# A change to a kernel

A Trainium2 kernel in Tile. Each change is traced through the code before it is run; then its result is given, and at the end why.

## The inputs

From the reference program:

~~~python
D_MODEL = 1024
BATCH = 1
SEQ = 256
DEPTH = 2
CTX_LEN = 256
GRID_W = 64
HEAD_DIM = 64
N_Q_HEADS = 4
N_KV_HEADS = 2
Q_PER_KV = N_Q_HEADS // N_KV_HEADS
Q_W = N_Q_HEADS * HEAD_DIM
KV_W = N_KV_HEADS * HEAD_DIM
FOURIER_GROUPS = 4
FOURIER_GROUP_W = 64
F_W = FOURIER_GROUPS * FOURIER_GROUP_W
N_BRANCH = 4
BRANCH_W = 256
IN_W = 3 * (Q_W + 2 * KV_W) + F_W + N_BRANCH * D_MODEL
Q_BLOCK = 128
WINDOW = 128
NA_KH_MAX = 8
NA_KW = 16
ROPE_THETA = 10000.0
N_EXPERTS = 16
EXPERT_FF = 1024
EC_CAPACITY = 2
N_MOD = 6
DN_ALPHA = (2 * DEPTH) ** 0.25
DN_BETA = (8 * DEPTH) ** -0.25
LN_EPS = 1e-6
RMS_EPS = 1e-6
NEG_INF = -1e30
kernel_name = "hybrid_gated_mixers_ec_moe_dit"
_drawn_inputs = setup_inputs
def setup_inputs(seed: int = 0) -> dict:
    key = jax.random.key(seed)
    ks = jax.random.split(key, 22)
    L, D, E, F = DEPTH, D_MODEL, N_EXPERTS, EXPERT_FF
    def nrm(k, shape, s):
        return jax.random.normal(k, shape, jnp.float32) * s
    return {
        "x": nrm(ks[0], (BATCH, SEQ, D), 1.0),
        "c": nrm(ks[1], (BATCH, D), 1.0),
        "ctx": nrm(ks[2], (BATCH, CTX_LEN, D), 1.0),
        "c_ctx": nrm(ks[3], (D,), 1.0),
        "w_mod": nrm(ks[4], (L, D, N_MOD * D), 0.5 * D ** -0.5),
        "b_mod": nrm(ks[5], (L, N_MOD * D), 0.02),
        "w_in": nrm(ks[6], (L, D, IN_W), D ** -0.5),
        "qk_gain": 1.0 + nrm(ks[7], (L, 2, HEAD_DIM), 0.1),
        "sink_logit": nrm(ks[8], (L, N_Q_HEADS), 0.5),
        "na_rpb": nrm(ks[9], (L, N_Q_HEADS, 2 * NA_KH_MAX - 1, 2 * NA_KW - 1), 0.5),
        "w_branch": nrm(ks[10], (L, N_BRANCH, BRANCH_W, D), DN_BETA * BRANCH_W ** -0.5),
        "w_out": nrm(ks[11], (L, D, D), DN_BETA * D ** -0.5),
        "ln1_g": 1.0 + nrm(ks[12], (L, D), 0.1),
        "ln1_b": nrm(ks[13], (L, D), 0.02),
        "w_router": nrm(ks[14], (L, D, E), D ** -0.5),
        "w_gate": nrm(ks[15], (L, E, D, F), D ** -0.5),
        "w_up": nrm(ks[16], (L, E, D, F), D ** -0.5),
        "w_down": nrm(ks[17], (L, E, F, D), DN_BETA * F ** -0.5),
        "ln2_g": 1.0 + nrm(ks[18], (L, D), 0.1),
        "ln2_b": nrm(ks[19], (L, D), 0.02),
    }
def setup_inputs(seed=0):
    import zlib
    import numpy as np
    out = dict(_drawn_inputs(seed))
    spreads = {}
    factors = {'ctx': 8.0,
     'c_ctx': 4.642,
     'b_mod': 8.0,
     'qk_gain': 8.0,
     'sink_logit': 171.72,
     'na_rpb': 8.0}
    for name, (base, spread) in spreads.items():
        noise = np.random.default_rng([zlib.crc32(name.encode()), seed]).standard_normal(out[name].shape)
        drawn = base * np.exp(spread * noise) if base else spread * noise
        out[name] = __import__('jax').numpy.asarray(drawn.astype(out[name].dtype))
    for name, factor in factors.items():
        out[name] = (out[name] * factor).astype(out[name].dtype)
    return out
~~~

## The kernel

This version passes the check below. Parts that the changes do not touch are left out, as marked.

~~~python
# ... lines 1 to 6 stand in the diff
from concourse._compat import with_exitstack
F32 = mybir.dt.float32
F32R = mybir.dt.float32r
AF = mybir.ActivationFunctionType
OP = mybir.AluOpType
AX = mybir.AxisListType.X
PSUM = bass.MemoryType.PSUM
D = 1024
S = 256
L = 2
NE = 16
# ... lines 18 to 24 left out
MIX = {"a": (0, 512), "f": (512, 256), "c": (768, 512), "d": (1280, 512)}
BR = {"a": 0, "f": 1, "c": 2, "d": 3}
# ... lines 27 to 33 left out
def constants():
# ... lines 35 to 42 left out
    ch = np.arange(64)
# ... lines 44 to 64 left out
    ok = (kc[None, :] >= c0[:128, None]) & (kc[None, :] < c0[:128, None] + 16)
# ... lines 66 to 75 left out
def trunk(ctx: ExitStack, tc: tile.TileContext, x, c, ctx_in, c_ctx, w_mod, b_mod, w_in, qk_gain,
# ... lines 77 to 79 left out
    V, A, G, T = nc.vector, nc.scalar, nc.gpsimd, nc.tensor
    ctx.enter_context(tc.manual_schedule(engines={mybir.EngineType.SP, mybir.EngineType.Pool}))
    one = ctx.enter_context(tc.tile_pool(name="one", bufs=1))
# ... lines 83 to 95 stand in the diff
        return pool.tile(shape, dt, name="st", tag="st", bufs=12)
    def ps_mm(shape=(128, 512)):
        return psum.tile(list(shape), F32, name="mm", tag="mm", bufs=4)
    def ps_t(shape=(128, 512)):
        return psum.tile(list(shape), F32, name="pt", tag="pt", bufs=2)
    def ps_s():
        return psum.tile([128, 2, 512], F32, name="ps", tag="ps", bufs=1)
    def bcast_row(ap, n):
        return bass.AP(tensor=ap.tensor, offset=ap.offset, ap=[[0, 128], [1, n]])
    idsel = one.tile([128, 144], F32, name="idsel")
# ... lines 106 to 113 stand in the diff
        return cst[:, a:b]
    cs_t = const("cs").rearrange("p (t n) -> p t n", t=2)
    cos_t = const("cos").rearrange("p (t n) -> p t n", t=2)
    sin_t = const("sin").rearrange("p (t n) -> p t n", t=2)
    win_t = const("win").rearrange("p (t n) -> p t n", t=2)
    ones = one.tile([128, 128], F32, name="ones")
# ... lines 120 to 125 left out
    for l in range(L):
        bT.append(one.tile([128, 48], F32, name=f"bT{l}"))
        modT.append(one.tile([128, 12, 4, 2], F32, name=f"modT{l}"))
        lnT.append(one.tile([128, 4, 8], F32, name=f"lnT{l}"))
    affp = one.tile([128, 2, 2, 32], F32, name="affp")
    V.memset(affp, 0.0)
    def load_bias(l):
        bsrc = t2([48, 128])
        G.dma_start(bsrc, b_mod[l].rearrange("(k p) -> k p", p=128))
        p = ps_t([128, 48])
        T.transpose(p, bsrc, ident[0:48, 0:48])
        V.tensor_copy(bT[l], p)
        lsrc = t2([32, 128])
        for n, v in enumerate((ln1_g, ln1_b, ln2_g, ln2_b)):
            G.dma_start(lsrc[8 * n:8 * n + 8], v[l].rearrange("(k p) -> k p", p=128))
        p = ps_t([128, 32])
        T.transpose(p, lsrc, ident[0:32, 0:32])
        V.tensor_copy(lnT[l].rearrange("p n k -> p (n k)"), p)
    def silu_c():
        e = t2([16, 128])
        A.activation(e, csrc, AF.Exp, scale=-1.0)
        V.tensor_scalar(e, e, 1.0, None, op0=OP.add)
# ... lines 148 to 152 left out
    RAW = {}
    def mod_raw(l, ch):
        out_ = []
        for hf in range(2):
            def go(t, hf=hf):
                nc.sync.dma_start(t, w_mod[l, hf * 512:hf * 512 + 512, ch * 512:ch * 512 + 512]
                                  .rearrange("(k p) n -> p k n", p=128))
            out_.append((("mod", l, ch, hf), [128, 4, 512], go))
        return out_
    mrows = {}
    def mod_mm(l, ch):
        p = ps_t()
        for r in range(2):
            for g in range(4):
                kt = 4 * r + g
                T.matmul(p[g * 32:g * 32 + 32, :], c_st[:, kt, :], RAW["mod", l, ch, r][:, g, :],
                         start=r == 0, stop=r == 1)
        m = t2([128, 512])
        mrows[l, ch] = m
        V.tensor_copy(m, p)
    def mod_tr(l, ch):
        p = ps_t([128, 4, 2])
        for g in range(4):
            T.matmul(p[:, g], mrows[l, ch][:, g * 128:g * 128 + 128], sel[:, 0:2], start=True, stop=True)
        mt = modT[l][:, ch]
        V.tensor_tensor(mt, p, bT[l][:, ch * 4:ch * 4 + 4].unsqueeze(2).to_broadcast([128, 4, 2]), op=OP.add)
        if ch in (2, 3, 8, 9):
            V.tensor_scalar(mt, mt, 1.0, None, op0=OP.add)
    AB = {}
    def affine(l, half):
        ab = one.tile([128, 2, 8, 2], F32, name=f"ab{l}{half}")
        sh, sc_ = (modT[l][:, 2 * m:2 * m + 2].rearrange("p c g j -> p (c g) j") for m in (3 * half, 3 * half + 1))
# ... lines 185 to 187 left out
        else:
            g_, b_ = (lnT[l][:, 0], lnT[l][:, 1]) if half else (lnT[l - 1][:, 2], lnT[l - 1][:, 3])
# ... lines 190 to 208 left out
    def in_raw(l, m):
        c0, n = MIX[m]
        res = []
        if m == "f":
            def go(t):
                nc.sync.dma_start(t, w_in[l, :, c0:c0 + n].rearrange("(k p) n -> p k n", p=128))
            return [(("in", l, m, 0), [128, 8, 256], go)]
        for hf in range(2):
            def go(t, hf=hf):
                nc.sync.dma_start(t, w_in[l, hf * 512:hf * 512 + 512, c0:c0 + n]
                                  .rearrange("(k p) n -> p k n", p=128))
            res.append((("in", l, m, hf), [128, 4, 512], go))
        return res
    def gate_raw(l, i, dp):
        c0 = GATE0 + i * D + dp * 256
        def go(t):
            nc.sync.dma_start(t, w_in[l, :, c0:c0 + 256].rearrange("(k p) n -> p k n", p=128))
        return (("gate", l, i, dp), [128, 8, 256], go)
    def wb_raw(l, i):
        def go(t):
            nc.sync.dma_start(t, w_branch[l, i].rearrange("(k p) n -> p k n", p=128))
        return (("wb", l, i), [128, 2, D], go)
    def wo_raw(l, n, hf):
        def go(t):
            nc.sync.dma_start(t, w_out[l, hf * 512:hf * 512 + 512, n * 512:n * 512 + 512]
                              .rearrange("(k p) n -> p k n", p=128))
        return (("wo", l, n, hf), [128, 4, 512], go)
    def ex_raw(l, e, kind, q):
        w = {"g": w_gate, "u": w_up, "d": w_down}[kind]
        def go(t):
            nc.sync.dma_start(t, w[l, e, q * 256:q * 256 + 256, :].rearrange("(k p) n -> p k n", p=128))
        return (("ex", l, e, kind, q), [128, 2, D], go)
# ... lines 241 to 247 stand in the diff
    events = []
# ... lines 249 to 262 stand in the diff
        NTOK = NT * 128
        hs = st_.get("h")
        loc = {}
        def ut_alloc():
            loc["uh"] = [w8([128, 4, 512], F32R) for _ in range(2)]
            loc["ul"] = [w8([128, 4, 512], F32R) for _ in range(2)]
        def ut(kt):
            hs_ = st_["h"]
            p = ps_t([128, 4, 128])
            for t in range(4):
                T.transpose(p[:, t], hs_[t][:, kt * 128:kt * 128 + 128], ident)
            u = t2([128, 512])
            V.tensor_scalar(u[:, 0:256], p[:, 0:2].rearrange("p t n -> p (t n)"), mod_a(l, 0, kt, 0),
                            mod_b(l, 0, kt, 0), op0=OP.mult, op1=OP.add)
            A.activation(u[:, 256:512], p[:, 2:4].rearrange("p t n -> p (t n)"), AF.Identity,
# ... lines 278 to 295 stand in the diff
            loc["snk"] = snk
            wr = one.tile([128, 8, 32], F32, name="wr", tag="wr")
            G.memset(wr, 0.0)
            G.dma_start(wr[:, :, 0:NE], w_router[l].rearrange("(k p) e -> p k e", p=128))
            loc["wr"] = wr
        def bias_table():
# ... lines 302 to 315 left out
        def proj_unit(m, kp):
            c0, n = MIX[m]
            nts = 4 if (not last or m != "f") else 2
            for t in range(nts):
                a = 256 if last and t >= 2 else 0
# ... lines 321 to 333 stand in the diff
                        if t == 0:
                            loc["g"] = b4([128, 4, 256])
                        A.activation(loc["g"][:, t], p, AF.Copy)
                    else:
                        xt = t2([128, 512])
                        A.activation(xt[:, a:512], p, AF.Copy)
# ... lines 340 to 348 stand in the diff
            b4_ = b.rearrange("p h (f b d) -> p h f b d", f=2, b=2)
            sn = sin_t[:, t].rearrange("p (f b d) -> p f b d", f=2, b=2)
# ... lines 351 to 416 stand in the diff
                    a = 128 * (1 - t)
                    V.tensor_tensor(s[:, :, a:a + 128], s[:, :, a:a + 128],
                                    win_t[:, t].unsqueeze(1).to_broadcast([128, 2, 128]), op=OP.add)
                if m == "d":
                    a = (2 - 2 * t) * 64
                    tzv = loc["tz"][kv].rearrange("p h s k -> p h (s k)")[:, :, a:a + 256]
                    V.tensor_tensor(s[:, :, 0:256], s[:, :, 0:256], tzv, op=OP.add)
                    s4 = s[:, :, 0:256].rearrange("p h (r k) -> p h r k", k=64)
                    V.tensor_tensor(s4, s4, const("nam").unsqueeze(1).unsqueeze(1).to_broadcast([128, 2, 4, 64]),
                                    op=OP.add)
                sv = s
                snk = loc["snk"][:, :, 2 * kv:2 * kv + 2]
            else:
# ... lines 430 to 438 stand in the diff
                snk = loc["snk"]
            if m == "c":
                if u[0] == "lat":
                    V.tensor_reduce(nm[:, 0:ng], sv, axis=AX, op=OP.max)
                    V.tensor_tensor(nm[:, 0:ng], nm[:, 0:ng], snk[:, 1], op=OP.max)
                    sk = snk[:, 0]
                else:
                    nv = nm[:, 0:4].rearrange("p (h k) -> p h k", h=2)
                    V.tensor_reduce(nv, sv, axis=AX, op=OP.max)
                    V.tensor_tensor(nv, nv, snk[:, 1].rearrange("p (k h) -> p h k", h=2), op=OP.max)
                    sk = snk[:, 0].rearrange("p (k h) -> p h k", h=2)
                V.tensor_scalar(nm[:, 0:ng], nm[:, 0:ng], -0.125, None, op0=OP.mult)
            else:
                dst = nm[:, 0:ng] if ng == 2 else nm[:, 0:4].rearrange("p (h k) -> p h k", h=2)
                V.tensor_reduce(dst, sv, axis=AX, op=OP.max)
                V.tensor_scalar(nm[:, 0:ng], nm[:, 0:ng], -0.125, None, op0=OP.mult)
            for n, (hh, a, b, _h) in enumerate(groups):
                A.activation(P[:, hh, a:b], s[:, hh, a:b], AF.Exp, scale=0.125, bias=nm[:, n:n + 1],
                             accum_out=rs[:, n:n + 1])
            if m == "c":
                es = st([128, 8])
                ev_ = es[:, 0:ng] if ng == 2 else es[:, 0:4].rearrange("p (h k) -> p h k", h=2)
                nv_ = nm[:, 0:ng] if ng == 2 else nm[:, 0:4].rearrange("p (h k) -> p h k", h=2)
                V.tensor_tensor(ev_, nv_, sk, op=OP.add)
                A.activation(es[:, 0:ng], es[:, 0:ng], AF.Exp)
                V.tensor_tensor(rs[:, 0:ng], rs[:, 0:ng], es[:, 0:ng], op=OP.add)
            V.reciprocal(rs[:, 0:ng], rs[:, 0:ng])
            for n, (hh, a, b, _h) in enumerate(groups):
                V.tensor_scalar(P[:, hh, a:b], P[:, hh, a:b], rs[:, n:n + 1], None, op0=OP.mult)
            loc["P", m, u] = P
        def p_tr(m, u):
            P = loc["P", m, u]
            if u[0] == "lat":
                pt = b4([128, 4, 2, 128], "pt")
                for a in range(2):
                    p = ps_t([128, 2, 2, 128])
                    for k2 in range(2):
                        kt = 2 * a + k2
                        for hh in range(2):
                            T.transpose(p[:, k2, hh], P[:, hh, kt * 128:kt * 128 + 128], ident)
                    dst = pt[:, 2 * a:2 * a + 2]
                    (A.activation(dst, p, AF.Copy) if a else V.tensor_copy(dst, p))
            else:
                pt = b4([128, 2, 2, 2, 128], "pt")
                for kt in range(2):
                    p = ps_t([128, 2, 2, 128])
                    for kv in range(2):
                        for hh in range(2):
                            a = kv * 256 + kt * 128
                            T.transpose(p[:, kv, hh], P[:, hh, a:a + 128], ident)
                    dst = pt[:, kt]
                    (A.activation(dst, p, AF.Copy) if kt else V.tensor_copy(dst, p))
# ... lines 491 to 497 stand in the diff
                for kt in range(4):
# ... lines 499 to 505 stand in the diff
                for kv in range(2):
                    for kt in range(2):
# ... lines 508 to 514 stand in the diff
                us += [("ctx", t) for t in (2, 3)]
            return us
        def fourier_a(s):
            g = loc["g"]
            AS = b4([128, 2, 512])
            for ct in range(2):
                p = ps_t()
                for t in range(2):
                    T.matmul(p, g[:, 2 * s + t, ct * 128:ct * 128 + 128], cs_t[:, t], start=t == 0, stop=t == 1)
                (A.activation(AS[:, ct], p, AF.Copy) if ct else V.tensor_copy(AS[:, ct], p))
            loc["as", s] = AS
        def fourier_b(s):
            AS = loc["as", s]
            o = ps_t([128, 2, 256])
# ... lines 529 to 575 stand in the diff
                for r in t:
                    G.tensor_scalar(r, r, scale, None, op0=OP.mult)
            loc[key] = t
        def residual(dst, z, key):
            g_, b_ = loc[key]
            G.tensor_tensor(dst, z, g_, op=OP.mult)
            G.tensor_tensor(dst, dst, b_, op=OP.add)
        def y_mm(n, t):
            p = ps_mm()
            k = 0
            for kt in range(8):
                hi, lo = split_done["wo", l, n, kt // 4]
                mh, ml = loc["mh", kt // 4][:, kt % 4], loc["ml", kt // 4][:, kt % 4]
                ts = slice(t * 128, t * 128 + 128)
                for aa, bb in ((mh, hi), (mh, lo), (ml, hi)):
                    T.matmul(p, aa[:, ts], bb[:, kt % 4], start=k == 0, stop=k == 23)
                    k += 1
            return p
# ... lines 594 to 605 left out
        def ln_stats(bn):
# ... lines 607 to 609 left out
            G.tensor_tensor(ag[:, 3:4], ag[:, 2:3], neg_half[:, 0:1], op=OP.pow)
            return ag[:, 0:1], ag[:, 3:4]
        def normalise(h, bn):
            mu, rstd = ln_stats(bn)
            V.tensor_scalar(h, h, mu, rstd, op0=OP.subtract, op1=OP.mult)
        NS = NT // 2
# ... lines 616 to 622 stand in the diff
                    kt = 4 * hf + k
                    T.transpose(p[:, k], z[:, kt * 128:kt * 128 + 128], ident)
                for k in range(4):
                    kt = 4 * hf + k
                    if k % 2:
                        A.activation(u[:, kt], p[:, k], AF.Identity, scale=mod_a(l, 1, kt, s), bias=mod_b(l, 1, kt, s))
# ... lines 629 to 639 left out
            sm, e = st([128, 4]), st([128, NE])
# ... lines 641 to 644 left out
        def choose():
# ... lines 646 to 664 left out
            V.tensor_tensor(mk, p, mk, op=OP.mult)
            loc["mk"] = mk
# ... lines 667 to 673 stand in the diff
                    V.tensor_tensor(loc["oh"][t][:, es, s * 32:s * 32 + 32],
                                    loc["mk"][:, t, s * 32 + 4 * gr:s * 32 + 4 * gr + 4].unsqueeze(2)
                                    .to_broadcast([128, 4, 32]),
# ... lines 677 to 683 stand in the diff
                p = ps_mm([128, 4, NS, 2, 32])
                for q in range(4):
                    kt = 4 * k4 + q
                    for s in range(NS):
# ... lines 688 to 691 left out
                for q in range(4):
                    kt = 4 * k4 + q
                    for s in range(NS):
                        dst = xs[k4][:, q, 2 * hf:2 * hf + 2, s * 32:s * 32 + 32]
# ... lines 696 to 701 left out
        def scat_mat(gr):
            ow = t2([128, NS, 2, 4, 32])
            for s in range(NS):
                for t in range(2):
                    G.tensor_tensor(ow[:, s, t], loc["oh"][t][:, 4 * gr:4 * gr + 4, s * 32:s * 32 + 32],
                                    affp[:, t, s, 4 * gr:4 * gr + 4].unsqueeze(2).to_broadcast([128, 4, 32]),
                                    op=OP.mult)
            p = ps_t([128, NS, 2, 128])
# ... lines 710 to 719 stand in the diff
            A.activation(a, pg, AF.Tanh, scale=0.5)
            V.scalar_tensor_tensor(a, a, 1.0, pg, op0=OP.add, op1=OP.mult)
            V.scalar_tensor_tensor(a, a, 0.5, pu, op0=OP.mult, op1=OP.mult)
            return a
        def gu0(e):
            xs = loc["xs", e // 4]
# ... lines 726 to 733 left out
        def down0(e, a):
# ... lines 735 to 747 left out
            for dh in range(2):
                for s in range(2):
                    src = pd[dh * 64 + s * 32:dh * 64 + s * 32 + 32]
                    q0 = dh * 64 + s * 32
                    V.tensor_tensor(loc["y", e // 4][s][r:r + 32, dh * 512:dh * 512 + 512], src,
                                    gbc[l, 5, s][q0:q0 + 32, dh * 512:dh * 512 + 512], op=OP.mult)
        def gu1(e):
            xs = loc["xs", e // 4]
# ... lines 756 to 794 left out
        def moe_end(t):
# ... lines 796 to 803 left out
            g_, b_ = loc["ln2"]
            for n in range(2):
                s = slice(n * 512, n * 512 + 512)
# ... lines 807 to 812 stand in the diff
        marks = set()
        def run_fill(n):
            for _ in range(n):
                if fill:
                    fn, raws, mark = fill.popleft()
                    ev(fn, raws)
                    if mark:
                        marks.add(mark)
        def until(mark):
            while mark not in marks:
                run_fill(1)
# ... lines 824 to 827 left out
        def attn_fill(m):
# ... lines 829 to 841 left out
        if l == 0:
            def start():
                silu_c()
                load_bias(0)
            ev(start)
# ... lines 847 to 853 stand in the diff
            ev(lambda kt=kt: ut(kt))
        if l == 0:
            ev(lambda: None, [(("cst",), None, lambda _: nc.sync.dma_start(cst, consts))])
# ... lines 857 to 863 left out
        modq = deque()
        if l == 0:
            for ch in range(4, 12):
# ... lines 867 to 964 stand in the diff
            y_post(n, t, p)
            if n == 1:
                normalise(st_["h"][t], loc["bn", t])
                route(t)
# ... lines 969 to 982 stand in the diff
            onehot(0)
            gather(0, 0)
# ... lines 985 to 993 left out
        for e in range(NE):
# ... lines 995 to 997 left out
            gr = e // 4
# ... lines 999 to 1030 left out
    for j, (fn, rs) in enumerate(events):
# ... lines 1032 to 1059 left out
    arrays, args = {}, []
# ... lines 1061 to 1064 left out
    for i, (shape, dtype) in enumerate(_OUTS):
# ... lines 1066 to 1072 left out
~~~

## The check

Each version is built for the chip and then run in the instruction-level simulator with its race detector on. The run must end, and the outputs must be finite and agree with the reference within bounds. A version can fail by a data race, a semaphore race, a deadlock, NaN or inf, wrong values, a read of memory that it has not written, or a refusal by the build. The simulator fills memory that was never written with NaN and refuses most reads of bytes that still belong to an earlier tile. Tile gives a tile its slot at its first write; tiles of one tag take their slots in the order in which the code first writes them, while other ready work may be reordered; a deadlock over slots is found when the kernel is built.

## Change 1, to the kernel above

~~~diff
--- before.py
+++ after.py
@@ -1,6 +1,6 @@
 import math
 from collections import deque
-from contextlib import ExitStack
+from contextlib import ExitStack, contextmanager
 import concourse.bass as bass
 import concourse.tile as tile
 from concourse import mybir
@@ -83,13 +83,15 @@
     pool = ctx.enter_context(tc.tile_pool(name="pool", bufs=1))
     psum = ctx.enter_context(tc.tile_pool(name="psum", bufs=1, space=PSUM))
     N_RAW, N_W8, N_T2 = 4, 8, 7
-    N4 = {"b4": 10, "qk": 4, "p": 2, "pt": 2}
+    N4 = {"b4": 10, "p": 2, "pt": 2}
     def raw_t(shape):
         return pool.tile(shape, F32, name="raw", tag="raw", bufs=N_RAW)
     def w8(shape, dt=F32):
         return pool.tile(shape, dt, name="w8", tag="w8", bufs=N_W8)
-    def b4(shape, tag="b4"):
-        return pool.tile(shape, F32, name=tag, tag=tag, bufs=N4[tag])
+    def b4(shape, tag="b4", dt=F32):
+        return pool.tile(shape, dt, name=tag, tag=tag, bufs=N4[tag])
+    def big(shape, tag, dt=F32):
+        return pool.tile(shape, dt, name=tag, tag=tag, bufs=1)
     def t2(shape, dt=F32):
         return pool.tile(shape, dt, name="t2", tag="t2", bufs=N_T2)
     def st(shape, dt=F32):
@@ -106,8 +108,8 @@
     A.dma_start(idsel, ident_in)
     ident, sel = idsel[:, 0:128], idsel[:, 128:144]
     csrc = one.tile([16, 128], F32, name="csrc")
-    G.dma_start(csrc[0:8], c.rearrange("o (k p) -> (o k) p", p=128))
-    G.dma_start(csrc[8:16], c_ctx.rearrange("(k p) -> k p", p=128))
+    nc.sync.dma_start(csrc[0:8], c.rearrange("o (k p) -> (o k) p", p=128))
+    nc.sync.dma_start(csrc[8:16], c_ctx.rearrange("(k p) -> k p", p=128))
     cst = one.tile([128, N_CONST], F32, name="cst")
     def const(n):
         a, b = CONST_COLS[n]
@@ -241,7 +243,7 @@
     def load_h():
         st_["h"] = []
         for t in range(4):
-            h = b4([128, D])
+            h = b4([128, D], "pt" if t % 2 else "p")
             src = x[0] if t < 2 else ctx_in[0]
             nc.sync.dma_start(h, src[(t % 2) * 128:(t % 2) * 128 + 128, :])
             st_["h"].append(h)
@@ -249,14 +251,33 @@
     def ev(fn, raws=(), lead=None):
         events.append((fn, list(raws)))
     split_done = {}
-    def split(key):
-        src = RAW[key]
-        shape = [128, src.shape[1], src.shape[2]]
-        hi, lo = w8(shape, F32R), w8(shape, F32R)
-        A.activation(hi, src, AF.Copy)
+    tail = {}
+    @contextmanager
+    def inorder(*engines):
+        with ExitStack() as es:
+            for e in engines:
+                if e in tail:
+                    es.enter_context(tc.issue_after(tail[e]))
+            start = len(nc.cur_bb.bb.instructions)
+            yield
+        for i in nc.cur_bb.bb.instructions[start:]:
+            if i.engine in engines:
+                tail[i.engine] = i
+    def split(key, src, alloc):
+        shape = list(src.shape)
+        hi, lo = alloc(shape), alloc(shape)
+        with inorder(mybir.EngineType.Activation):
+            A.activation(hi, src, AF.Copy)
         V.tensor_tensor(lo, src, hi.bitcast(F32), op=OP.subtract)
         split_done[key] = (hi, lo)
+    def ws(shape):
+        return b4(shape, dt=F32R)
+    def wbs(shape, dt=F32R):
+        return pool.tile(shape, dt, name="wbs", tag="wbs", bufs=4)
     st_ = {}
+    def main(fn, *args):
+        with inorder(mybir.EngineType.PE):
+            return fn(*args)
     def layer(l):
         last = l == L - 1
         NT = 2 if last else 4
@@ -278,18 +299,15 @@
                          scale=mod_a(l, 0, kt, 1), bias=mod_b(l, 0, kt, 1))
             hi, lo = loc["uh"][kt // 4][:, kt % 4], loc["ul"][kt // 4][:, kt % 4]
             A.activation(hi, u, AF.Copy)
-            V.tensor_tensor(lo, u, hi.bitcast(F32), op=OP.subtract)
+            G.tensor_tensor(lo, u, hi.bitcast(F32), op=OP.subtract)
         def uh(kt, a, b):
             return loc["uh"][kt // 4][:, kt % 4, a:b]
         def ul(kt, a, b):
             return loc["ul"][kt // 4][:, kt % 4, a:b]
         def small_loads():
-            g6 = one.tile([128, 6, 64], F32, name="g6", tag="g6")
             gq = pool.tile([128, 2, 64], F32, name="gq", tag="gq")
             G.dma_start(gq, bass.AP(tensor=qk_gain.tensor, offset=qk_gain.offset + l * 128, ap=[[0, 128], [1, 128]]))
-            V.tensor_copy(g6[:, 0:4], gq[:, 0:1].to_broadcast([128, 4, 64]))
-            V.tensor_copy(g6[:, 4:6], gq[:, 1:2].to_broadcast([128, 2, 64]))
-            loc["g6"] = g6
+            loc["gq"] = gq
             snk = pool.tile([128, 2, 4], F32, name="snk", tag="snk")
             G.dma_start(snk[:, 0], bass.AP(tensor=sink_logit.tensor, offset=sink_logit.offset + l * 4, ap=[[0, 128], [1, 4]]))
             V.tensor_scalar(snk[:, 1], snk[:, 0], 8.0, None, op0=OP.mult)
@@ -321,13 +339,10 @@
                 if kp == 0:
                     acc[m, t] = ps_mm([128, n - a])
                 p = acc[m, t]
+                hi, lo = split_done["in", l, m, kp]
                 for kt in (2 * kp, 2 * kp + 1):
-                    key = ("in", l, m, 0 if m == "f" else kt // 4)
-                    hi, lo = split_done[key]
-                    kk = kt if m == "f" else kt % 4
-                    ts = slice(t * 128, t * 128 + 128)
                     for i, (uu, ww) in enumerate(((uh, hi), (uh, lo), (ul, hi))):
-                        T.matmul(p, uu(kt, t * 128, t * 128 + 128), ww[:, kk, a:n],
+                        T.matmul(p, uu(kt, t * 128, t * 128 + 128), ww[:, kt % 2, a:n],
                                  start=kt == 0 and i == 0, stop=kt == 7 and i == 2)
                 if kp == 3:
                     if m == "f":
@@ -340,9 +355,9 @@
                         loc["x", m, t] = xt
         qk, vv = {}, {}
         def post_alloc(m):
-            qk[m] = (b4([128, 2, 512], "qk"), b4([128, 2, 512], "qk"))
-            vv[m] = pool.tile([128, 4, 128], F32, name="v", tag="v", bufs=2)
-        def rope(dst, src, t, nh):
+            qk[m] = (big([128, 4, 512], "q8", F32R), big([128, 3, 512], "k8", F32R))
+            vv[m] = pool.tile([128, 4, 128], F32, name="v", tag="v", bufs=1)
+        def rope(src, t, nh):
             b = t2([128, 6, 64])[:, 0:nh]
             cb = cos_t[:, t].unsqueeze(1).to_broadcast([128, nh, 64])
             s4 = src.rearrange("p h (f b d) -> p h f b d", f=2, b=2)
@@ -351,66 +366,78 @@
             for blk in range(2):
                 V.tensor_tensor(b4_[:, :, :, blk], s4[:, :, :, 1 - blk],
                                 sn[:, :, blk].unsqueeze(1).to_broadcast([128, nh, 2, 16]), op=OP.mult)
-            V.tensor_tensor(dst, src, cb, op=OP.mult)
-            return b
+            V.tensor_tensor(src, src, cb, op=OP.mult)
+            V.tensor_tensor(src, src, b, op=OP.add)
         def post_vec(m, t):
             xt = loc["x", m, t]
             lat = t < 2
             nq = 0 if last and not lat else 4
             h0 = 4 - nq
             nh = nq + 2
-            xv = xt[:, 0:384].rearrange("p (h d) -> p h d", d=64)[:, h0:6]
+            src = xt[:, 0:384].rearrange("p (h d) -> p h d", d=64)[:, h0:6]
             A.activation(vv[m][:, t], xt[:, 384:512], AF.Copy)
-            o = t2([128, 8, 64])
-            ov_k = o[:, 4:8].rearrange("p (k u) d -> p k u d", u=2)
-            src = xv
             if m == "a":
                 sq = t2([128, 6, 64])[:, 0:nh]
-                A.activation(sq, xv, AF.Square)
+                A.activation(sq, src, AF.Square)
                 ss = st([128, 8])
                 V.tensor_reduce(ss[:, 0:nh], sq, axis=AX, op=OP.add)
                 V.tensor_scalar(ss[:, 0:nh], ss[:, 0:nh], 1.0 / 64, EPS, op0=OP.mult, op1=OP.add)
                 G.tensor_tensor(ss[:, 0:nh], ss[:, 0:nh], neg_half[:, 0:nh], op=OP.pow)
-                xn = t2([128, 6, 64])[:, 0:nh]
-                V.tensor_tensor(xn, xv, ss[:, 0:nh].unsqueeze(2).to_broadcast([128, nh, 64]), op=OP.mult)
-                V.tensor_tensor(xn, xn, loc["g6"][:, h0:6], op=OP.mult)
-                src = xn
+                V.tensor_tensor(src, src, ss[:, 0:nh].unsqueeze(2).to_broadcast([128, nh, 64]), op=OP.mult)
+                if nq:
+                    V.tensor_tensor(src[:, 0:4], src[:, 0:4], loc["gq"][:, 0:1].to_broadcast([128, 4, 64]), op=OP.mult)
+                V.tensor_tensor(src[:, nq:nh], src[:, nq:nh], loc["gq"][:, 1:2].to_broadcast([128, 2, 64]), op=OP.mult)
             if lat and m != "d":
-                a_ = t2([128, 6, 64])[:, 0:nh]
-                b_ = rope(a_, src, t, nh)
-                if nq:
-                    V.tensor_tensor(o[:, 0:4], a_[:, 0:4], b_[:, 0:4], op=OP.add)
-                V.tensor_tensor(ov_k, a_[:, nq:nh].unsqueeze(2).to_broadcast([128, 2, 2, 64]),
-                                b_[:, nq:nh].unsqueeze(2).to_broadcast([128, 2, 2, 64]), op=OP.add)
-            else:
-                if nq:
-                    V.tensor_copy(o[:, 0:4], src[:, 0:4])
-                V.tensor_copy(ov_k, src[:, nq:nh].unsqueeze(2).to_broadcast([128, 2, 2, 64]))
-            loc["o", m, t] = o
+                rope(src, t, nh)
+            ok = t2([128, 6, 64], F32R)
+            kv_ = src[:, nq:nh]
+            A.activation(ok[:, 0:4].rearrange("p (k u) d -> p k u d", u=2),
+                         kv_.unsqueeze(2).to_broadcast([128, 2, 2, 64]), AF.Copy)
+            V.tensor_tensor(ok[:, 4:6], kv_, ok[:, 0:4].rearrange("p (k u) d -> p k u d", u=2)[:, :, 0].bitcast(F32),
+                            op=OP.subtract)
+            oq = None
+            if nq:
+                oq = t2([128, 4, 2, 64], F32R)
+                for kv in range(2):
+                    hs2 = slice(2 * kv, 2 * kv + 2)
+                    A.activation(oq[:, hs2, kv], src[:, hs2], AF.Copy)
+                    V.tensor_tensor(oq[:, hs2, 1 - kv], src[:, hs2], oq[:, hs2, kv].bitcast(F32), op=OP.subtract)
+            loc["o", m, t] = oq, ok
         def post_tr(m, t):
-            o = loc["o", m, t].rearrange("p h d -> p (h d)")
-            p = ps_t([128, 4, 128])
-            has_q = not (last and t >= 2)
-            for b in range(0 if has_q else 2, 4):
-                T.transpose(p[:, b], o[:, b * 128:b * 128 + 128], ident)
+            oq, ok = loc["o", m, t]
             qT, kT = qk[m]
-            if has_q:
-                A.activation(qT[:, :, t * 128:t * 128 + 128], p[:, 0:2], AF.Copy)
-            V.tensor_copy(kT[:, :, t * 128:t * 128 + 128], p[:, 2:4])
+            ts = slice(t * 128, t * 128 + 128)
+            if oq is not None:
+                p = ps_t([128, 4, 128])
+                for b in range(4):
+                    T.transpose(p[:, b], oq[:, b].rearrange("p s d -> p (s d)").bitcast(F32), ident)
+                A.activation(qT[:, :, ts], p, AF.Copy)
+            p = ps_t([128, 3, 128])
+            for b in range(3):
+                T.transpose(p[:, b], ok[:, 2 * b:2 * b + 2].rearrange("p s d -> p (s d)").bitcast(F32), ident)
+            V.tensor_copy(kT[:, :, ts], p)
         br = {}
         def br_alloc(m):
-            br[BR[m]] = b4([128, 2, 512])
+            br[BR[m]] = w8([128, 2, 2, NTOK], F32R)
+        def br_out(m, src, kv, ts):
+            hi, lo = br[BR[m]][:, 0, kv, ts], br[BR[m]][:, 1, kv, ts]
+            A.activation(hi, src, AF.Copy)
+            V.tensor_tensor(lo, src, hi.bitcast(F32), op=OP.subtract)
         def scores(m, u):
             qT, kT = qk[m]
             s = ps_s()
+            def qk_mm(dst, h, t, k0, k1):
+                kv = h // 2
+                r = slice(64 * kv, 64 * kv + 64)
+                ts = slice(t * 128, t * 128 + 128)
+                T.matmul(dst, qT[:, h, ts], kT[:, kv, k0:k1], start=True, stop=False)
+                T.matmul(dst, qT[r, h, ts], kT[r, 2, k0:k1], start=False, stop=True)
             nm, rs = st([128, 8]), st([128, 8])
             P = b4([128, 2, 512], "p")
             if u[0] == "lat":
                 _, t, kv = u
                 for hh in range(2):
-                    q0 = hh * 64
-                    T.matmul(s[:, hh], qT[q0:q0 + 64, kv, t * 128:t * 128 + 128], kT[q0:q0 + 64, kv, 0:512],
-                             start=True, stop=True)
+                    qk_mm(s[:, hh], 2 * kv + hh, t, 0, 512)
                 groups = [(hh, 0, 512, 2 * kv + hh) for hh in range(2)]
                 ng = 2
                 if m == "c":
@@ -430,9 +457,7 @@
                 _, t = u
                 for kv in range(2):
                     for hh in range(2):
-                        q0 = hh * 64
-                        T.matmul(s[:, hh, kv * 256:kv * 256 + 256], qT[q0:q0 + 64, kv, t * 128:t * 128 + 128],
-                                 kT[q0:q0 + 64, kv, 256:512], start=True, stop=True)
+                        qk_mm(s[:, hh, kv * 256:kv * 256 + 256], 2 * kv + hh, t, 256, 512)
                 groups = [(hh, kv * 256, kv * 256 + 256, 2 * kv + hh) for hh in range(2) for kv in range(2)]
                 ng = 4
                 sv = s.rearrange("p h (k n) -> p h k n", k=2)
@@ -491,7 +516,6 @@
             loc["pt", m, u] = pt
         def pv(m, u):
             pt = loc["pt", m, u]
-            b = br[BR[m]]
             if u[0] == "lat":
                 _, t, kv = u
                 o = ps_t([128, 128])
@@ -499,7 +523,7 @@
                     for hh in range(2):
                         T.matmul(o[hh * 64:hh * 64 + 64], vv[m][:, kt, kv * 64:kv * 64 + 64], pt[:, kt, hh],
                                  start=kt == 0, stop=kt == 3)
-                A.activation(b[:, kv, t * 128:t * 128 + 128], o, AF.Copy)
+                br_out(m, o, kv, slice(t * 128, t * 128 + 128))
             else:
                 _, t = u
                 o = ps_t([128, 2, 128])
@@ -508,7 +532,7 @@
                         for hh in range(2):
                             T.matmul(o[hh * 64:hh * 64 + 64, kv], vv[m][:, 2 + kt, kv * 64:kv * 64 + 64],
                                      pt[:, kt, kv, hh], start=kt == 0, stop=kt == 1)
-                A.activation(b[:, :, t * 128:t * 128 + 128], o, AF.Copy)
+                br_out(m, o, slice(0, 2), slice(t * 128, t * 128 + 128))
         def units():
             us = [("lat", t, kv) for t in range(2) for kv in range(2)]
             if not last:
@@ -529,47 +553,50 @@
             for ct in range(2):
                 T.matmul(o[:, ct], const("cc"), AS[:, ct, 0:256], start=True, stop=False)
                 T.matmul(o[:, ct], const("sc"), AS[:, ct, 256:512], start=False, stop=True)
-            A.activation(br[BR["f"]][:, :, s * 256:s * 256 + 256], o, AF.Copy)
+            br_out("f", o, slice(0, 2), slice(s * 256, s * 256 + 256))
         mg = {}
         def gate_mm(i, dt):
-            hi, lo = split_done["gate", l, i, dt // 2]
-            o = (dt % 2) * 128
+            hi, lo = split_done["gate", l, i, dt]
             p = ps_mm([128, NTOK])
             n = 0
             for kt in range(8):
                 for ww, uu in ((hi, uh), (lo, uh), (hi, ul)):
-                    T.matmul(p, ww[:, kt, o:o + 128], uu(kt, 0, NTOK), start=n == 0, stop=n == 23)
+                    T.matmul(p, ww[:, kt], uu(kt, 0, NTOK), start=n == 0, stop=n == 23)
                     n += 1
             loc["gp"] = p
         def prod_mm(i, dt):
-            wb = RAW["wb", l, i]
+            hi, lo = split_done["wb", l, i, dt // 2]
+            o = (dt % 2) * 128
             p = ps_mm([128, NTOK])
+            n = 0
             for k in range(2):
-                T.matmul(p, wb[:, k, dt * 128:dt * 128 + 128], br[i][:, k, 0:NTOK], start=k == 0, stop=k == 1)
+                for ww, j in ((hi, 0), (lo, 0), (hi, 1)):
+                    T.matmul(p, ww[:, k, o:o + 128], br[i][:, j, k], start=n == 0, stop=n == 5)
+                    n += 1
             return p
         def gate_post(i, dt, gp, pp):
             e = t2([128, NTOK])
             A.activation(e, gp, AF.Tanh, scale=0.5)
-            if i == 0:
-                if dt % 2 == 0:
-                    mg[dt // 2] = b4([128, 2, 512])
-                V.scalar_tensor_tensor(mg[dt // 2][:, dt % 2, 0:NTOK], e, 1.0, pp, op0=OP.add, op1=OP.mult)
+            q = 1024 // NTOK
+            if i == ORDER[0]:
+                if dt % q == 0:
+                    mg[dt // q] = b4([128, q, NTOK])
+                V.scalar_tensor_tensor(mg[dt // q][:, dt % q], e, 1.0, pp, op0=OP.add, op1=OP.mult)
             else:
                 V.scalar_tensor_tensor(e, e, 1.0, pp, op0=OP.add, op1=OP.mult)
-                m = mg[dt // 2][:, dt % 2, 0:NTOK]
+                m = mg[dt // q][:, dt % q]
                 G.tensor_tensor(m, m, e, op=OP.add)
         def merged_split(hf):
-            hi, lo = w8([128, 4, 512], F32R), w8([128, 4, 512], F32R)
+            hi, lo = w8([128, 4, NTOK], F32R), w8([128, 4, NTOK], F32R)
             loc["mh", hf], loc["ml", hf] = hi, lo
-            for q in range(2):
-                src = mg[2 * hf + q][:, :, 0:NTOK]
-                h_, l_ = hi[:, 2 * q:2 * q + 2, 0:NTOK], lo[:, 2 * q:2 * q + 2, 0:NTOK]
-                A.activation(h_, src, AF.Copy, scale=0.5)
-                for k in range(2):
-                    V.scalar_tensor_tensor(l_[:, k], src[:, k], 0.5, h_[:, k].bitcast(F32),
-                                           op0=OP.mult, op1=OP.subtract)
+            q = 1024 // NTOK
+            for k in range(4):
+                dt = 4 * hf + k
+                src = mg[dt // q][:, dt % q]
+                A.activation(hi[:, k], src, AF.Copy, scale=0.5)
+                V.scalar_tensor_tensor(lo[:, k], src, 0.5, hi[:, k].bitcast(F32), op0=OP.mult, op1=OP.subtract)
         def ln_rows(key, g_, b_, scale):
-            t = (b4([128, D], "p"), b4([128, D], "pt"))
+            t = (b4([128, D]), b4([128, D]))
             G.dma_start(t[0], bcast_row(g_, D))
             G.dma_start(t[1], bcast_row(b_, D))
             if scale != 1.0:
@@ -616,7 +643,7 @@
         def route(t):
             z = st_["h"][t]
             s = t // 2
-            u = b4([128, 8, 128], "pt" if t % 2 else "p")
+            u = b4([128, 8, 128])
             for hf in range(2):
                 p = ps_t([128, 4, 128])
                 for k in range(4):
@@ -667,7 +694,8 @@
         W = 32 * NS
         def onehot(gr):
             if gr == 0:
-                loc["oh"] = [b4([128, NE, W], "qk") for _ in range(2)]
+                o = big([128, 2, NE, W], "q8")
+                loc["oh"] = [o[:, 0], o[:, 1]]
             es = slice(4 * gr, 4 * gr + 4)
             for t in range(2):
                 for s in range(NS):
@@ -677,7 +705,7 @@
                                     const("iota").unsqueeze(1).to_broadcast([128, 4, 32]), op=OP.is_equal)
         def gather(gr, hf):
             if hf == 0:
-                loc["xs", gr] = [b4([128, 4, 4, W], g) for g in ("p", "pt")]
+                loc["xs", gr] = [b4([128, 4, 4, W]) for g in range(2)]
             xs = loc["xs", gr]
             e0 = 4 * gr + 2 * hf
             for k4 in range(2):
@@ -710,10 +738,11 @@
             for s in range(NS):
                 for t in range(2):
                     T.transpose(p[:, s, t], ow[:, s, t].rearrange("p e c -> p (e c)"), ident)
-            sm = pool.tile([128, NS, 2, 128], F32, name="sm", tag="sm", bufs=2)
+            sm = wbs([128, NS, 2, 128], F32)
             A.activation(sm, p, AF.Copy)
             loc["sm", gr] = sm
-            loc["y", gr] = [b4([128, D], "qk") for _ in range(NS)]
+            y = big([128, NS, D], "k8")
+            loc["y", gr] = [y[:, s] for s in range(NS)]
         moe = {}
         def swiglu(n, pg, pu):
             a = t2([n, 512])
@@ -807,6 +836,7 @@
                 V.scalar_tensor_tensor(h[:, s], h[:, s], mu, g_[:, s], op0=OP.subtract, op1=OP.mult)
                 V.scalar_tensor_tensor(h[:, s], h[:, s], rstd, b_[:, s], op0=OP.mult, op1=OP.add)
                 nc.sync.dma_start(out[0, t * 128:t * 128 + 128, s], h[:, s])
+        ORDER = (1, 0, 2, 3)
         fill = deque()
         def f_(fn, raws=(), mark=None):
             fill.append((fn, list(raws), mark))
@@ -847,7 +877,8 @@
             for ch in range(4):
                 ev(lambda ch=ch: mod_mm(0, ch), mod_raw(0, ch))
                 ev(lambda ch=ch: mod_tr(0, ch))
-            ev(lambda: None, [(("x",), None, lambda _: load_h())])
+                if ch == 2:
+                    ev(lambda: None, [(("x",), None, lambda _: load_h())])
             ev(lambda: affine(0, 0))
         ev(ut_alloc)
         for kt in range(8):
@@ -867,98 +898,94 @@
                 modq.append((0, ch))
             for ch in range(12):
                 modq.append((1, ch))
-        ms = ["a", "f", "c", "d"]
-        raws = []
-        for m in ms:
-            raws += [(m, r) for r in in_raw(l, m)]
-        seq = []
-        for m in ms:
+        def filler(n):
+            run_fill(n)
+            if modq:
+                ll, ch = modq.popleft()
+                if (ll, ch) == (1, 0):
+                    ev(lambda: load_bias(1))
+                ev(lambda: mod_mm(ll, ch), mod_raw(ll, ch))
+                ev(lambda: mod_tr(ll, ch))
+        def proj(m):
+            rs = {r[0][3]: r for r in in_raw(l, m)}
+            n = MIX[m][1]
+            def sp(kp):
+                key = ("in", l, m, 0 if m == "f" else kp // 2)
+                k0 = 2 * kp if m == "f" else 2 * (kp % 2)
+                need = [rs[key[3]]] if kp == 0 or (m != "f" and kp == 2) else []
+                ev(lambda: split(("in", l, m, kp), RAW[key][:, k0:k0 + 2], ws), need)
+            if m != "f":
+                ev(lambda: post_alloc(m))
+            sp(0)
             for kp in range(4):
-                seq.append((m, kp))
-        loaded = set()
-        def split_ev(key, r):
-            ev(lambda: split(key), [r])
-        order = {}
-        for m in ms:
-            rs = in_raw(l, m)
-            for r in rs:
-                hf = r[0][3]
-                order[(m, 2 * hf)] = r
-        keys = list(order)
-        nxt = 0
-        for n, (m, kp) in enumerate(seq):
-            while nxt < len(keys) and seq.index(keys[nxt]) <= n + 1:
-                r = order[keys[nxt]]
-                split_ev(r[0], r)
-                nxt += 1
-            if kp == 0 and m != "f":
-                ev(lambda m=m: post_alloc(m))
-            if kp == 2 and m == "d":
-                ev(bias_table)
-            ev(lambda m=m, kp=kp: proj_unit(m, kp))
-            if kp == 3:
-                if m == "f":
-                    def al():
-                        br_alloc("f")
-                    f_(al)
-                    for s in range(NS):
-                        f_(lambda s=s: fourier_a(s))
-                        f_(lambda s=s: fourier_b(s), mark=("br", 1) if s == NS - 1 else None)
-                else:
-                    for t in range(4):
-                        ev(lambda m=m, t=t: post_vec(m, t))
-                        f_(lambda m=m, t=t: post_tr(m, t))
-                    attn_fill(m)
-            run_fill(2)
-            if modq and n % 2 == 1 and n > 1:
-                ll, ch = modq.popleft()
-                ev(lambda ll=ll, ch=ch: (load_bias(1) if (ll, ch) == (1, 0) else None))
-                ev(lambda ll=ll, ch=ch: mod_mm(ll, ch), mod_raw(ll, ch))
-                ev(lambda ll=ll, ch=ch: mod_tr(ll, ch))
-        tiles = [(i, dp) for i in range(4) for dp in range(4)]
-        r0 = gate_raw(l, 0, 0)
-        split_ev(r0[0], r0)
+                if kp < 3:
+                    sp(kp + 1)
+                ev(lambda kp=kp: main(proj_unit, m, kp))
+                filler(1)
+            if m == "f":
+                f_(br_alloc_f)
+                for s in range(NS):
+                    f_(lambda s=s: fourier_a(s))
+                    f_(lambda s=s: fourier_b(s), mark=("br", 1) if s == NS - 1 else None)
+            else:
+                for t in range(4):
+                    ev(lambda t=t: post_vec(m, t))
+                    ev(lambda t=t: post_tr(m, t))
+                attn_fill(m)
+        def br_alloc_f():
+            br_alloc("f")
         pend = [None]
-        for n, (i, dp) in enumerate(tiles):
-            if dp == 0:
-                until(("br", i))
-                ev(lambda: None, [wb_raw(l, i)])
-            for d2 in range(2):
-                dt = dp * 2 + d2
-                def unit(i=i, dt=dt):
-                    gate_mm(i, dt)
-                    pp = prod_mm(i, dt)
+        def gate(i):
+            until(("br", i))
+            def sp(dt):
+                dp, d2 = divmod(dt, 2)
+                r = gate_raw(l, i, dp)
+                if dt == 0:
+                    ev(lambda: None, [wb_raw(l, i)])
+                ev(lambda: split(("gate", l, i, dt), RAW[r[0]][:, :, d2 * 128:d2 * 128 + 128], ws),
+                   [] if d2 else [r])
+                if d2 == 0:
+                    ev(lambda: split(("wb", l, i, dp), RAW["wb", l, i][:, :, dp * 256:dp * 256 + 256], wbs))
+            sp(0)
+            for dt in range(8):
+                def unit(dt=dt):
+                    main(gate_mm, i, dt)
+                    pp = main(prod_mm, i, dt)
                     prev, pend[0] = pend[0], (i, dt, loc["gp"], pp)
                     if prev:
                         gate_post(*prev)
-                if d2 == 0 and n + 1 < len(tiles):
-                    r = gate_raw(l, *tiles[n + 1])
-                    split_ev(r[0], r)
+                if dt < 7:
+                    sp(dt + 1)
                 ev(unit)
-                run_fill(1 if len(fill) < 20 else 2)
-            if modq and n % 1 == 0:
-                for _ in range(2 if len(modq) > 16 - n else 1):
-                    if not modq:
-                        break
-                    ll, ch = modq.popleft()
-                    ev(lambda ll=ll, ch=ch: (load_bias(1) if (ll, ch) == (1, 0) else None))
-                    ev(lambda ll=ll, ch=ch: mod_mm(ll, ch), mod_raw(ll, ch))
-                    ev(lambda ll=ll, ch=ch: mod_tr(ll, ch))
+                filler(2 if len(fill) > 8 else 1)
+            def flush():
+                prev, pend[0] = pend[0], None
+                gate_post(*prev)
+            ev(flush)
+        proj("a")
+        proj("f")
+        gate(1)
+        proj("c")
+        gate(0)
+        proj("d")
+        ev(bias_table)
+        gate(2)
+        gate(3)
         while fill:
             run_fill(1)
-        def last_gate():
-            gate_post(*pend[0])
         if l == 0:
-            ev(lambda: None, [(("hre",), None, lambda _: load_h())])
-        ev(last_gate)
+            ev(load_h)
         def prep():
             for j in range(NS):
                 g_bcast(l, 2, j)
             affine(l, 1)
         ev(prep)
         ev(lambda: merged_split(0))
+        def sp_wo(n, hf):
+            r = wo_raw(l, n, hf)
+            ev(lambda: split(r[0], RAW[r[0]], lambda sh: w8(sh, F32R)), [r])
         for hf in range(2):
-            split_ev(("wo", l, 0, hf), wo_raw(l, 0, hf))
+            sp_wo(0, hf)
         ev(lambda: merged_split(1))
         yp = [None]
         def y_done(n, t, p):
@@ -969,14 +996,14 @@
         for n in range(2):
             for t in range(NT):
                 def unit(n=n, t=t):
-                    p = y_mm(n, t)
+                    p = main(y_mm, n, t)
                     prev, yp[0] = yp[0], (n, t, p)
                     if prev:
                         y_done(*prev)
                 ev(unit)
                 if n == 0 and t == NT - 1:
                     for hf in range(2):
-                        split_ev(("wo", l, 1, hf), wo_raw(l, 1, hf))
+                        sp_wo(1, hf)
         def y_last():
             y_done(*yp[0])
             choose()
~~~

### Trace

1. Diff, in order.
- Imports: `contextmanager`.
- Pools: `qk` (4 slots) goes; `b4` gains a dtype; `big` has one buffer.
- `csrc` loads move to the SP queue.
- `load_h`: four 4 KiB tiles, now in `p`/`pt`.
- `inorder`, `split(key, src, alloc)`, `ws` (tag b4), `wbs` (4 buffers), `main`.
- `ut`: `lo` on GpSimd. `g6` gives way to `gq`.
- `proj_unit`: one split per pair of k-tiles. `qk[m]` becomes `q8`/`k8`; `v` drops to one buffer.
- `rope`, `post_vec`, `post_tr`, `scores`: hi/lo operands.
- `br` becomes w8 `[128,2,2,NTOK]` through `br_out`.
- Gates, products, `mg`, `merged_split`, `ln_rows`, `route`, `onehot`, `gather`, `sm`, `y`: new tags or shapes.
- Event order: proj a, f, gate 1, proj c, gate 0, proj d, gates 2 and 3.

2. Do the score operands pair correctly? For head 0, `oq[:, hs2, kv]` puts hi in sub-slot 0 and lo in 1; for head 2 hi is in 1 and lo in 0. After the transpose, rows 64·kv to 64·kv+63 of `qT[:, h]` hold hi and the other rows lo. `ok[:, 0:4]` is k0hi, k0hi, k1hi, k1hi, so `kT[:, kv]` carries khi in both halves; `kT[:, 2]` has k0lo in rows 0-63 and k1lo in 64-127. The full matmul gives qhi·khi + qlo·khi. The second, rows `r`, adds qhi·klo. The algebra closes.

3. Bank state: the context case opens two groups in bank `hh`, columns 0:256 and then 256:512. Would the second `start=True` destroy the first? The Trainium skill's PSUM page says `first_mm` clears bits across the bank, not data. Each `qk_mm` ends before the next call on that bank in code, and its operands are ready together, so the first sum is complete. Different row tiles in one bank are another hazard on that page: between a 0-63 and a 64-127 matmul to bank `hh` stands a full 128-row matmul, which shares rows with both.

4. Is `src` overwritten too early in `post_vec`? `sq` reads it before the multiply; in `rope`, both `blk` trips fill `b` from `src` before `src *= cos` and `src += b`. These are tracked tile accesses. In layer 1 with t=2, nq=0 and h0=4, so `src` is columns 256:384, which `xt[:, a:512]` with a=256 wrote.

5. t2 has 7 slots. At m="a", four `x` tiles are live, then `sq`, `b`, `ok`, `oq`: eight. `sq` is released by the reduction before `oq` is first written, and `post_tr(t)` now follows directly. It fits.

6. b4 has 10 slots. Gates in layer 0: `mg` holds 1024/512=2 dts per tile, so four tiles; the splits peak at four (sp(dt+1) beside sp(dt)). Eight, plus the table of `bias_table`, whose allocation is not printed. If slots run short, sp(dt+1) waits for `gate_mm(dt)`, which needs nothing later. In layer 1 `mg` is two tiles of `[128,4,256]`.

7. w8 has 8 slots of 8 KiB: `uh` 2, `ul` 2, `br` 4 (2·2·512·4 = 8192 bytes). Merged hi/lo (2), wo (4) and the second merged pair (2) come after the gates in code: again 8. The n=1 wo splits wait for the n=0 `y_mm`, issued before them. No cycle.

8. `p` and `pt`: do the h tiles starve attention in layer 1? `load_h`, which runs in layer 0 only, puts h[0], h[2] in `p`, h[1], h[3] in `pt`. In layer 1 NT=2 and the h tiles are layer 0's `moe` tiles, in b4: h[2] and h[3] are last read by `ut`, and both slots of each tag remain for `P` and `pt`. A later `P` waits for the earlier unit's `p_tr`, which depends on nothing in the later unit. In the expert phase all four are taken, and `route`, `gather` and `ln_rows` have moved to b4.

9. Single-buffered `q8`, `k8`, `v`: could proj d collide with attention c left in the queue? `attn_fill` is left out. Its number of entries is not counted here; suppose gate 0's eight calls and proj d's four leave one in layer 0, the last `pv(c)`. Then `vv[d]`'s first write waits for that `pv`, later in code. Does `pv` need anything behind it? Its `ps_t` tile comes after those of `post_tr(d)`, which need only `oq`, `ok` and `q8`/`k8`, free once scores c are done. The four held `x` tiles plus `ok`, `oq` make six of seven t2 slots. So `post_tr(d)` proceeds, `pv(c)` runs and `v` is freed. Layer 1 with four units drains fully.

10. The `inorder` chains: PE main matmuls and ACT split copies are linked in code order. Each main matmul waits on splits or branches emitted before it (`until(("br", i))`), and each split waits on slots freed by earlier main matmuls. The chain points the same way as the slots do.

11. raw has 4 slots: wb, one gate, two mod halves are exactly four, and the gate tile's second reader comes next in order. `RAW` keeps its key for the second half, as the multiply-read wb already required. wbs: two `dp` pairs, four slots; `sm` at 2·2·128·4 = 2 KiB matches.

12. Gate order: `ORDER[0]` is 1, gate 1 runs first and creates every `mg[dt // q]`; gates 0, 2 and 3 add on GpSimd, all in SBUF. `flush` finishes the pending pair before proj takes its four `mm` tiles. `br_out` has one PSUM input on VectorE, which the Trainium skill's PSUM page allows; `ut`'s GpSimd subtract touches SBUF only. `merged_split` and `y_mm` index NTOK consistently.

13. Space: q8 + k8 = 16 KiB, equal to the old qk; wbs +8, sm -4, v -2, g6 -1.5: about half a KiB more. The total cannot be formed.

14. `y` in `k8` is one tile for both streams, `[128,NS,D]` = 8 KiB. In layer 0 the old qk left two slots after `oh`, so one group there too; layer 1 loses a second buffer, and its loop is left out.

15. Forecast: no fault is established. The riskiest new access is the write of `vv[d]` and `qk[d]` in single buffers while attention c may be queued; it closes because `post_tr(d)` does not depend on `vv`. Residual risk lies in the unprinted `attn_fill`, the expert loop and the space total.

Verdict before the run: it passes the check (chance of passing: 75 in 100).

### Result

The version failed with a data race.

~~~text
PsumBankConflict: PSUM bank conflict (core 0): PE WRITE(ps_1025) and the earlier PE WRITE(ps_1025) both use PSUM bank 6, partitions 0-31, and nothing orders them: the earlier instruction is PE instruction #453 and engine PE is only synchronized with PE instructions through #435. PSUM collision: two Tensor Engine matmuls from different row tiles (stationary operands at SBUF partitions 0 and 64, tiling mode 64x128) write the same PSUM bank quadrant (partitions 0-127 and 0-127) without ordering. The PE array runs different row tiles of one tiling mode concurrently; on trn2 this is NRT error 1004 (PSUM_COLLISION) at 4 or more fp32 columns per matmul and silently wrong sums at 1-2 columns.
Prior Instruction I-1030 :  PE Matmult out=[dt.float32@ps_1025_set:[[1024, 128], [1, 256]]] in=[dt.float32r@k8_330_set+1280:[[1536, 64], [1, 256]], dt.float32r@q8_329_set+256:[[2048, 64], [1, 128]]] start_tensor_calc=False stop_tensor_calc=True tile_size=(64, 128) tile_position=(0, 0) 
Current Instruction I-1034 :  PE Matmult out=[dt.float32@ps_1025_set+256:[[1024, 128], [1, 256]]] in=[dt.float32r@k8_330_set+99584:[[1536, 64], [1, 256]], dt.float32r@q8_329_set+132352:[[2048, 64], [1, 128]]] start_tensor_calc=False stop_tensor_calc=True tile_size=(64, 128) tile_position=(64, 0) 
~~~

## Trying a fix

The message names two PE writes of bank 6: I-1030, columns 0:256, tile_position (0, 0), and I-1034, at +256, tile_position (64, 0). Their q8 offsets, 256 and 132352 = 64*2048 + 1280, are heads 0 and 2 at t=2; their k8 offsets, 1280 and 99584 = 64*1536 + 1280, are both block 2. So these are the second matmuls of `qk_mm`, sliced by `r`, in the context case with hh=0: kv=0, then kv=1. Step 3 relied on the 128-row matmul between them, which supplies no completion wait; PE is synchronized only through #435. The change's `r` slices set this off. A repair must keep both kv off different row tiles in one bank. Full-height klo blocks do so without splitting `s`.

~~~diff
--- before.py
+++ after.py
@@ -356,5 +356,5 @@
         qk, vv = {}, {}
         def post_alloc(m):
-            qk[m] = (big([128, 4, 512], "q8", F32R), big([128, 3, 512], "k8", F32R))
+            qk[m] = (big([128, 4, 512], "q8", F32R), big([128, 4, 512], "k8", F32R))
             vv[m] = pool.tile([128, 4, 128], F32, name="v", tag="v", bufs=1)
         def rope(src, t, nh):
@@ -390,10 +390,11 @@
             if lat and m != "d":
                 rope(src, t, nh)
-            ok = t2([128, 6, 64], F32R)
+            ok = t2([128, 8, 64], F32R)
             kv_ = src[:, nq:nh]
             A.activation(ok[:, 0:4].rearrange("p (k u) d -> p k u d", u=2),
                          kv_.unsqueeze(2).to_broadcast([128, 2, 2, 64]), AF.Copy)
-            V.tensor_tensor(ok[:, 4:6], kv_, ok[:, 0:4].rearrange("p (k u) d -> p k u d", u=2)[:, :, 0].bitcast(F32),
-                            op=OP.subtract)
+            V.tensor_tensor(ok[:, 4:8].rearrange("p (k u) d -> p k u d", u=2),
+                            kv_.unsqueeze(2).to_broadcast([128, 2, 2, 64]),
+                            ok[:, 0:4].rearrange("p (k u) d -> p k u d", u=2).bitcast(F32), op=OP.subtract)
             oq = None
             if nq:
@@ -413,6 +414,6 @@
                     T.transpose(p[:, b], oq[:, b].rearrange("p s d -> p (s d)").bitcast(F32), ident)
                 A.activation(qT[:, :, ts], p, AF.Copy)
-            p = ps_t([128, 3, 128])
-            for b in range(3):
+            p = ps_t([128, 4, 128])
+            for b in range(4):
                 T.transpose(p[:, b], ok[:, 2 * b:2 * b + 2].rearrange("p s d -> p (s d)").bitcast(F32), ident)
             V.tensor_copy(kT[:, :, ts], p)
@@ -429,8 +430,7 @@
             def qk_mm(dst, h, t, k0, k1):
                 kv = h // 2
-                r = slice(64 * kv, 64 * kv + 64)
                 ts = slice(t * 128, t * 128 + 128)
                 T.matmul(dst, qT[:, h, ts], kT[:, kv, k0:k1], start=True, stop=False)
-                T.matmul(dst, qT[r, h, ts], kT[r, 2, k0:k1], start=False, stop=True)
+                T.matmul(dst, qT[:, h, ts], kT[:, 2 + kv, k0:k1], start=False, stop=True)
             nm, rs = st([128, 8]), st([128, 8])
             P = b4([128, 2, 512], "p")
~~~

Every score matmul now spans 128 rows, so no two row tiles meet in a bank. klo stands in both halves, which adds the small qlo·klo term and makes the sum qhi·khi + qlo·khi + qhi·klo + qlo·klo. `ok` fills a 2 KiB t2 slot, the transposes fill one bank, and `k8` grows to the 8 KiB that layer 0's `y` already reserves, so no space is added. The run may still reveal a fault in later phases that this race hid. Chance of passing: 82 in 100.

The patched version passed the check.

The run confirms that full-height klo blocks remove the conflict and that the check's numerical bounds hold; the patched version was not run on a chip. This cures the fault: the score matmuls no longer use different row tiles. The try's "must" is too strong: a synchronizing wait between the two writes, or separate banks for the two row tiles, would also satisfy the rule. It gives up the three-block `k8` and the half-height second matmul, adds a transpose per `post_tr`, and admits the qlo·klo term. Passing also clears the forecast's worry about later phases.

## Why change 1 failed

Two TensorE writes from different row tiles of one tiling mode must not overlap in one bank and quadrant. The Trainium skill's page "PSUM — Partial Sum Buffer" leaves that synchronization to software, and disjoint columns of the bank do not help. Before the change, `q0 = hh * 64` chose the row tile and `s[:, hh, ...]` the bank, so the two moved together.

Chip harm is unclear. An overlap is error 1004, but a full 128-row matmul for head 2 stands between the two in code, and whether it keeps them apart is not settled here.

The trace in hindsight. Step 3 reached the place, then closed it with "between a 0-63 and a 64-127 matmul to bank `hh` stands a full 128-row matmul, which shares rows with both". It took a matmul on shared rows as ordering. The race detector does not: it asks for a wait, since queue order is not enough across row tiles.

The printed code gave the warning: the removed lines and the new `r` take the row tile from different loop indices, while the context bank keeps `hh`. The patched version drops the row tiles instead of moving the bank.

Step 8's "In the expert phase all four are taken" holds for layer 0 only. The verdict does not turn on it. Step 13's half KiB recounts correctly.

To carry over. When a change moves a sub-array matmul's start partition to another loop index, list row tile against PSUM bank and quadrant for every iteration. Writes from two row tiles of one tiling mode to the same bank and quadrant need a wait or an explicit drain between them, and a matmul in between should not be taken as one.
